# A change to a kernel

A Trainium2 kernel in Tile for eight cores. Each change is traced through the code before it is run; then its result is given, and at the end why.

## The inputs

From the reference program:

~~~python
D_MODEL = 2048
BATCH = 1
SEQ = 512
DEPTH = 1
CHUNK = 64
D_MIX = D_MODEL
D_REC = D_MIX // 2
REC_BLOCKS = 8
REC_BLOCK_W = D_REC // REC_BLOCKS
CONV_W = 4
LRU_C = 8.0
D_ATT = D_MIX - D_REC
HEAD_DIM = 128
N_HEADS = D_ATT // HEAD_DIM
Q_BLOCK = 128
D_FF = -(-8 * D_MODEL // (3 * 256)) * 256
D_IN = 2 * D_REC + 3 * D_ATT + N_HEADS
EPS = 1e-6
kernel_name = "hymba_rglru_fox_adaln_block"
_drawn_inputs = setup_float32
def setup_float32(seed: int = 0) -> dict:
    key = jax.random.key(0)
    ks = jax.random.split(key, 24)
    f32 = jnp.float32
    nrm = lambda k, shape, s: jax.random.normal(k, shape, f32) * s
    a0 = jax.random.uniform(ks[10], (DEPTH, D_REC), f32, 0.9, 0.999)
    return {
        'x': jax.random.normal(ks[0], (BATCH, SEQ, D_MODEL), f32),
        'c': jax.random.normal(ks[1], (BATCH, D_MODEL), f32),
        'w_ada': nrm(ks[2], (DEPTH, D_MODEL, 6 * D_MODEL), 0.5 * D_MODEL ** -0.5),
        'b_ada': nrm(ks[3], (DEPTH, 6 * D_MODEL), 0.02),
        'g_mix': 1.0 + nrm(ks[4], (DEPTH, D_MODEL), 0.02),
        'w_in': nrm(ks[5], (DEPTH, D_MODEL, D_IN), D_MODEL ** -0.5),
        'conv_w': nrm(ks[6], (DEPTH, CONV_W, D_REC), CONV_W ** -0.5),
        'conv_b': nrm(ks[7], (DEPTH, D_REC), 0.02),
        'w_gate_a': nrm(ks[8], (DEPTH, REC_BLOCKS, REC_BLOCK_W, REC_BLOCK_W), REC_BLOCK_W ** -0.5),
        'b_gate_a': nrm(ks[9], (DEPTH, D_REC), 0.02),
        'w_gate_x': nrm(ks[11], (DEPTH, REC_BLOCKS, REC_BLOCK_W, REC_BLOCK_W), REC_BLOCK_W ** -0.5),
        'b_gate_x': nrm(ks[12], (DEPTH, D_REC), 0.02),
        'lru_logit': jnp.log(a0) - jnp.log1p(-a0),
        'b_forget': 2.0 + nrm(ks[13], (DEPTH, N_HEADS), 0.5),
        'g_q': 1.0 + nrm(ks[14], (DEPTH, HEAD_DIM), 0.02),
        'g_k': 1.0 + nrm(ks[15], (DEPTH, HEAD_DIM), 0.02),
        'g_out_rec': 1.0 + nrm(ks[16], (DEPTH, D_REC), 0.02),
        'g_out_att': 1.0 + nrm(ks[17], (DEPTH, D_ATT), 0.02),
        'w_out': nrm(ks[18], (DEPTH, D_MIX, D_MODEL), D_MIX ** -0.5),
        'g_ffn': 1.0 + nrm(ks[19], (DEPTH, D_MODEL), 0.02),
        'w_up': nrm(ks[20], (DEPTH, D_MODEL, 2 * D_FF), D_MODEL ** -0.5),
        'w_down': nrm(ks[21], (DEPTH, D_FF, D_MODEL), D_FF ** -0.5),
    }
def setup_float32(seed=0):
    import zlib
    import numpy as np
    out = dict(_drawn_inputs(seed))
    spreads = {}
    factors = {'g_mix': 8.0,
     'conv_b': 5.128,
     'b_gate_a': 25.655,
     'b_gate_x': 24.035,
     'g_q': 8.0,
     'g_k': 8.0,
     'g_out_rec': 25.243,
     'g_out_att': 24.831,
     'g_ffn': 8.0}
    for name, (base, spread) in spreads.items():
        noise = np.random.default_rng([zlib.crc32(name.encode()), seed]).standard_normal(out[name].shape)
        drawn = base * np.exp(spread * noise) if base else spread * noise
        out[name] = __import__('jax').numpy.asarray(drawn.astype(out[name].dtype))
    for name, factor in factors.items():
        out[name] = (out[name] * factor).astype(out[name].dtype)
    return out
def setup_inputs():
    return {k: jnp.asarray(v).astype(jnp.bfloat16) for k, v in setup_float32(0).items()}
~~~

## The kernel

This version passes the check below. Parts that the changes do not touch are left out, as marked.

~~~python
import concourse.bass as bass
import concourse.tile as tile
from concourse import mybir
from concourse.masks import make_causal_mask, make_identity
BF = mybir.dt.bfloat16
F32 = mybir.dt.float32
AF = mybir.ActivationFunctionType
OP = mybir.AluOpType
AX = mybir.AxisListType
ALL8 = ("core_a", "core_b", "hbm")
GROUPS = [list(range(8))]
D = 2048
SEQ = 512
CH = 256
NCH = SEQ // CH
TPC = CH // 128
KT = D // 128
FFL = 704
NFT = 5
EPS = 1e-6
DEPTH = 4
def input_shard_spec():
# ... lines 23 to 28 stand in the diff
        "g_out_rec": (None, ALL8),
        "g_out_att": (None, ALL8),
        "g_ffn": (None, ALL8),
        "b_forget": (None, ALL8),
        "w_gate_a": (None, ALL8, None, None),
        "w_gate_x": (None, ALL8, None, None),
        "w_out": (None, None, ALL8),
        "w_down": (None, None, ALL8),
    }
def kernel(tc: tile.TileContext, ins: dict, outs: list) -> None:
    nc = tc.nc
    out = outs[0]
    V, S, PE, G = nc.vector, nc.scalar, nc.tensor, nc.gpsimd
    def gather(dst, src, pat, sizes=None):
        with tc.collective(replica_groups=GROUPS, shared_outs=[dst], sems=1) as cc:
            (recv,) = cc.sems
            inc = cc.remote_dma_broadcast_einops(dst, src, remote_sem=recv, repeat=pat, sizes=sizes)
            cc.wait_inc(recv, inc, acquire=[dst])
    chain = []
    def sync_on(i, on, why):
        tc.add_manual_dep(i.ins, on.ins.name,
                          mybir.DependencyInfo(mybir.DependencyClass.Sync, mybir.DependencyReason.DATA), reason=why)
    def load(dst, src, after=None):
        i = nc.sync.dma_start(out=dst, in_=src)
        if len(chain) >= DEPTH:
            sync_on(i, chain[-DEPTH], "bound the loads in flight")
        if after is not None:
            sync_on(i, after, "keep the queue short for an exchange")
        chain.append(i)
        return i
    def load4(dst, src, after=None):
        for h in range(4):
            load(dst[:, 4 * h:4 * h + 4, :], src[:, 4 * h:4 * h + 4, :], after)
    ET = mybir.EngineType
    S.preload_act_table_set("natural_log_exp_and_others")
    with tc.manual_schedule(engines={ET.PE, ET.Pool, ET.SP}), \
         tc.sbuf_pool(name="big", bufs=1) as big, \
         tc.sbuf_pool(name="cst", bufs=1) as cst, \
         tc.sbuf_pool(name="wk", bufs=1) as wk, \
         tc.psum_pool(name="ps", bufs=1) as ps:
        pid = nc.sync.partition_id()
        pid_g = nc.gpsimd.partition_id()
        ident = cst.tile([128, 128], BF, name="ident")
        make_identity(nc, ident[:])
        identf = cst.tile([128, 128], F32, name="identf")
        V.tensor_copy(out=identf[:], in_=ident[:])
        mask = cst.tile([128, 128], BF, name="mask")
        make_causal_mask(nc, mask[:], mask_val=-1e30)
        onesb = cst.tile([128, 128], BF, name="onesb")
        V.memset(onesb[:], 1.0)
        onesf = cst.tile([128, 128], F32, name="onesf")
        V.memset(onesf[:], 1.0)
        epsb = cst.tile([128, 1], F32, name="epsb")
        V.memset(epsb[:], EPS)
        oneb = cst.tile([128, 1], F32, name="oneb")
# ... lines 84 to 123 stand in the diff
        G.dma_start(out=bf_b[:], in_=ins["b_forget"][0:1, 0:1].to_broadcast([128, 1]))
        wga = cst.tile([128, 128], BF, name="wga")
        wgx = cst.tile([128, 128], BF, name="wgx")
        G.dma_start(out=wga[:], in_=ins["w_gate_a"][0, 0])
        G.dma_start(out=wgx[:], in_=ins["w_gate_x"][0, 0])
        wa2 = [big.tile([128, 16, 2, 256], BF, name="wa2a", tag="ova"), big.tile([128, 16, 2, 256], BF, name="wa2b", tag="ovb")]
# ... lines 130 to 145 stand in the diff
            for r in range(8):
                base = r * FFL
                load(wdn[:, r * 5:r * 5 + 5, :], ins["w_down"][0, base:base + 640].rearrange("(i p) n -> p i n", p=128))
            for r in range(8):
                base = r * FFL
                load(wdn[16 * r:16 * r + 16, 40:44, :], ins["w_down"][0, base + 640:base + 704].rearrange("(a p) n -> p a n", p=16))
            return wdn
        def rstd_from(dst, ss, n, w):
            t = wk.tile([128, w], F32, name="rst_t", bufs=2)
            S.activation(out=t[:], in_=ss, func=AF.Ln, bias=epsb[:], scale=1.0 / n)
            S.activation(out=dst, in_=t[:], func=AF.Exp, scale=-0.5)
        ce = cst.tile([128, 16], F32, name="ce")
        V.tensor_scalar(out=ce[:], in0=c_s[:], scalar1=-40.0, scalar2=None, op0=OP.max)
        S.activation(out=ce[:], in_=ce[:], func=AF.Exp, scale=-1.0)
        V.tensor_scalar(out=ce[:], in0=ce[:], scalar1=1.0, scalar2=None, op0=OP.add)
        V.reciprocal(out=ce[:], in_=ce[:])
        V.tensor_tensor(out=ce[:], in0=ce[:], in1=c_s[:], op=OP.mult)
# ... lines 163 to 187 stand in the diff
        rb = [cst.tile([128, CH], F32, name=f"rb{c}") for c in range(NCH)]
        def bc_x(c):
            pb = ps.tile([128, CH], F32, name="prb", tag="mm", bufs=5)
            for j in range(TPC):
                dg = wk.tile([128, 128], F32, name="dg", bufs=2)
# ... lines 193 to 228 stand in the diff
        cw = lambda i: col2[:, i:i + 1]
        CONVB, BGA, BGX, LRU, GREC, GATT, GQ, GK, GFF, BADA = 4, 5, 6, 7, 8, 9, 10, 11, 12, 14
        sp = cst.tile([128, 4], F32, name="sp")
        S.activation(out=sp[:, 0:1], in_=cw(LRU), func=AF.Abs)
        S.activation(out=sp[:, 1:2], in_=sp[:, 0:1], func=AF.Exp, scale=-1.0)
        S.activation(out=sp[:, 2:3], in_=sp[:, 1:2], func=AF.Ln, bias=oneb[:])
        V.tensor_scalar(out=sp[:, 3:4], in0=cw(LRU), scalar1=-1.0, scalar2=0.0, op0=OP.mult, op1=OP.max)
        V.tensor_tensor(out=sp[:, 3:4], in0=sp[:, 3:4], in1=sp[:, 2:3], op=OP.add)
        nsp = cst.tile([128, 2], F32, name="nsp")
        V.tensor_scalar(out=nsp[:, 0:1], in0=sp[:, 3:4], scalar1=-8.0, scalar2=None, op0=OP.mult)
        V.tensor_scalar(out=nsp[:, 1:2], in0=sp[:, 3:4], scalar1=-16.0, scalar2=None, op0=OP.mult)
        gqs = cst.tile([128, 1], F32, name="gqs")
        V.tensor_scalar(out=gqs[:], in0=cw(GQ), scalar1=cw(GK), scalar2=128 ** -0.5, op0=OP.mult, op1=OP.mult)
        bfc = cst.tile([128, 1], F32, name="bfc")
        V.tensor_copy(out=bfc[:], in_=bf_b[:])
        cws = cst.tile([128, 1], F32, name="cws")
        V.tensor_reduce(out=cws[:], in_=col2[:, 0:4], axis=AX.X, op=OP.add)
        qn = cst.tile([128, SEQ], F32, name="qn")
        kn = cst.tile([128, SEQ], F32, name="kn")
        vs = cst.tile([128, 4, 128], BF, name="vs")
        ncum = cst.tile([1, SEQ], F32, name="ncum")
        xrb = cst.tile([128, 3 + SEQ], F32, name="xrb")
        hrec = cst.tile([128, SEQ], F32, name="hrec")
        yS = [cst.tile([128, CH + 4], F32, name=f"yS{c}") for c in range(NCH)]
# ... lines 253 to 259 stand in the diff
            V.tensor_tensor(out=q0[:], in0=p[:], in1=rb[c][:], op=OP.mult)
            return q0
        bias = cst.tile([128, 8], F32, name="bias")
        BQ, BK, BV, BX, BY, BVG, CBX, FB = range(8)
        def shift_bias(off, col):
            pb = ps.tile([128, 2], F32, name="pbias", tag="sm", bufs=1)
            for k in range(KT):
                PE.matmul(pb[:], win[:, k, off:off + 128], sh1b[:, k, :], start=(k == 0), stop=(k == KT - 1))
            V.tensor_reduce(out=bias[:, col:col + 1], in_=pb[:], axis=AX.X, op=OP.add)
        bc = lambda i: bias[:, i:i + 1]
        def norm_a(q0, b):
            sq = wk.tile([128, CH], BF, name="sq", tag="b1", bufs=4)
            S.activation(out=sq[:], in_=q0[:], func=AF.Square, bias=b)
            return sq
        def norm_b(c, q0, sq, b, g, dst):
            sl = slice(c * CH, c * CH + CH)
            pb = ps.tile([128, CH], F32, name="pb", tag="mm", bufs=5)
            PE.matmul(pb[:], onesb[:], sq[:], start=True, stop=True)
            ln = wk.tile([128, CH], F32, name="lnq", tag="f1", bufs=9)
            S.activation(out=ln[:], in_=pb[:], func=AF.Ln, bias=epsb[:], scale=1.0 / 128)
            S.activation(out=ln[:], in_=ln[:], func=AF.Exp, scale=-0.5)
            V.scalar_tensor_tensor(out=dst[:, sl], in0=q0[:], scalar=b, in1=ln[:], op0=OP.add, op1=OP.mult)
            if g is not None:
# ... lines 283 to 296 stand in the diff
            PE.matmul(pb[:], onesf[:], fs[:], start=True, stop=True)
            V.tensor_tensor(out=bc(FB), in0=pb[:], in1=bfc[:], op=OP.add)
        def forget(c):
            sl = slice(c * CH, c * CH + CH)
            z = zt[c]
            za = wk.tile([128, TPC], F32, name="za", bufs=2)
            S.activation(out=za[:], in_=z[:], func=AF.Abs)
            S.activation(out=za[:], in_=za[:], func=AF.Exp, scale=-1.0)
            S.activation(out=za[:], in_=za[:], func=AF.Ln, bias=oneb[:])
            lf = wk.tile([128, TPC], F32, name="lf", bufs=2)
            V.scalar_tensor_tensor(out=lf[:], in0=z[:], scalar=0.0, in1=za[:], op0=OP.min, op1=OP.subtract)
            return lf
        def forget_b(c, lf):
            sl = slice(c * CH, c * CH + CH)
            pr = ps.tile([1, CH], F32, name="pr", tag="sm", bufs=1)
            for j in range(TPC):
                PE.transpose(pr[0:1, j * 128:j * 128 + 128], lf[:, j:j + 1], identf[:])
            V.tensor_tensor_scan(out=ncum[0:1, sl], data0=onesf[0:1, 0:1].to_broadcast([1, CH]), data1=pr[:],
                                 initial=(0.0 if c == 0 else ncum[0:1, c * CH - 1:c * CH]), op0=OP.mult, op1=OP.subtract)
# ... lines 316 to 325 left out
        def put_ss(c, j, sq):
            pq = ps.tile([128, TPC], F32, name="pq", tag="sm", bufs=1)
            for t in range(TPC):
                PE.matmul(pq[:, t:t + 1], sq[:, t * 128:t * 128 + 128], onesb[:, 0:1], start=True, stop=True)
            ssv = yS[c][:, CH:CH + 4]
            V.tensor_copy(out=ssv[:, j * TPC:(j + 1) * TPC], in_=pq[:])
        def scores(c):
            res = []
            for j in range(TPC):
                qt = c * TPC + j
                kl = (qt + 1) * 128
                sc = ps.tile([128, SEQ], F32, name="sc", tag="mm", bufs=5)
                PE.matmul(sc[:, 0:kl], qn[:, qt * 128:qt * 128 + 128], kn[:, 0:kl], start=True, stop=False)
                PE.matmul(sc[:, 0:kl], onesf[0:1, :], ncum[0:1, 0:kl], start=False, stop=False)
                PE.matmul(sc[:, kl - 128:kl], ident[:], mask[:], start=False, stop=True)
                mx = wk.tile([128, 1], F32, name="mx", bufs=2)
                V.tensor_reduce(out=mx[:], in_=sc[:, 0:kl], axis=AX.X, op=OP.max, negate=True)
                pr = wk.tile([128, SEQ], BF, name="prob", bufs=2)
                sm = wk.tile([128, 1], F32, name="sm_", bufs=2)
                S.activation(out=pr[:, 0:kl], in_=sc[:, 0:kl], func=AF.Exp, bias=mx[:], accum_out=sm[:])
                res.append((kl, pr, sm))
            return res
        def values(c, res):
            pts = []
            for j, (kl, pr, sm) in enumerate(res):
                V.reciprocal(out=sm[:], in_=sm[:])
                V.tensor_scalar(out=pr[:, 0:kl], in0=pr[:, 0:kl], scalar1=sm[:], scalar2=None, op0=OP.mult)
                n = kl // 128
                tp = ps.tile([128, 4, 128], BF, name="tpp", tag="tp", bufs=2)
                for kt in range(n):
                    PE.transpose(tp[:, kt, :], pr[:, kt * 128:kt * 128 + 128], ident[:])
                pT = wk.tile([128, 4, 128], BF, name="pT", bufs=2)
                V.tensor_copy(out=pT[:, 0:n, :], in_=tp[:, 0:n, :])
                pts.append((n, pT))
            return pts
        def values_b(c, pts):
            py = ps.tile([128, CH], F32, name="py", tag="mm", bufs=5)
            for j, (n, pT) in enumerate(pts):
                for kt in range(n):
                    PE.matmul(py[:, j * 128:j * 128 + 128], vs[:, kt, :], pT[:, kt, :], start=(kt == 0), stop=(kt == n - 1))
            return put_y(c, 1, py[:], cw(GATT), bc(BV), bc(BVG))
# ... lines 367 to 373 stand in the diff
            u = wk.tile([128, CH], F32, name="u", tag="u", bufs=1)
            S.activation(out=u[:], in_=xrb[:, 3 + o:3 + o + CH], func=AF.Identity, scale=cw(3), bias=bc(CBX))
            for k in range(3):
                V.scalar_tensor_tensor(out=u[:], in0=xrb[:, o + k:o + k + CH], scalar=cw(k), in1=u[:], op0=OP.mult, op1=OP.add)
            ub = wk.tile([128, CH], BF, name="ub", tag="b1", bufs=4)
            S.copy(out=ub[:], in_=u[:])
            return u, ub
        def rec_gates(c, ub):
            pg = ps.tile([128, 2, CH], F32, name="pg", tag="mm", bufs=5)
            PE.matmul(pg[:, 0, :], wga[:], ub[:], start=True, stop=True)
            PE.matmul(pg[:, 1, :], wgx[:], ub[:], start=True, stop=True)
            e = wk.tile([128, 2, CH], F32, name="e", bufs=1)
            for i in range(2):
                V.tensor_scalar(out=e[:, i, :], in0=pg[:, i, :], scalar1=cw(BGA + i), scalar2=-40.0, op0=OP.add, op1=OP.max)
            S.activation(out=e[:], in_=e[:], func=AF.Exp, scale=-1.0)
            S.activation(out=e[:], in_=e[:], func=AF.Ln, bias=oneb[:])
            return e
        def rec_gates_b(e):
            r = wk.tile([128, CH], F32, name="r", tag="f1", bufs=9)
            S.activation(out=r[:], in_=e[:, 0, :], func=AF.Exp, scale=-1.0)
            m = wk.tile([128, CH], F32, name="m", tag="f1", bufs=9)
# ... lines 395 to 402 left out
        def rec_gelu_a(c):
            pyr = proj(c, YO)
            if c == 0:
                shift_bias(YO, BY)
            y1 = unscale(c, pyr, "y1")
            V.tensor_scalar(out=y1[:], in0=y1[:], scalar1=bc(BY), scalar2=None, op0=OP.add)
            return y1
        def rec_gelu_b(y1):
            y2 = wk.tile([128, CH], F32, name="y2", tag="f1", bufs=9)
            S.activation(out=y2[:], in_=y1[:], func=AF.Square)
            V.tensor_scalar(out=y2[:], in0=y2[:], scalar1=0.044715 * 1.5957691216057308, scalar2=1.5957691216057308, op0=OP.mult, op1=OP.add)
            V.tensor_tensor(out=y2[:], in0=y2[:], in1=y1[:], op=OP.mult)
            V.tensor_scalar(out=y2[:], in0=y2[:], scalar1=-40.0, scalar2=None, op0=OP.max)
            return y2
        def rec_gelu_c(y1, y2):
            S.activation(out=y2[:], in_=y2[:], func=AF.Exp, scale=-1.0)
            S.activation(out=y2[:], in_=y2[:], func=AF.Ln, bias=oneb[:])
            S.activation(out=y2[:], in_=y2[:], func=AF.Exp, scale=-1.0)
            V.tensor_tensor(out=y2[:], in0=y2[:], in1=y1[:], op=OP.mult)
            return y2
        def rec_scan(c, u, a, m):
            o = c * CH
            sl = slice(o, o + CH)
            V.tensor_tensor(out=u[:], in0=u[:], in1=m[:], op=OP.mult)
            V.tensor_tensor_scan(out=hrec[:, sl], data0=a[:], data1=u[:], initial=(0.0 if c == 0 else hrec[:, o - 1:o]),
                                 op0=OP.mult, op1=OP.add)
        def rec_out(c, y2):
            V.tensor_tensor(out=y2[:], in0=y2[:], in1=hrec[:, c * CH:c * CH + CH], op=OP.mult)
            return put_y(c, 0, y2[:], cw(GREC))
# ... lines 432 to 434 left out
        def ada_vec(s):
            mp = ps.tile([128, 2, 2], F32, name="m2p", tag="sm", bufs=1)
            for j in range(2):
                for k in range(16):
                    PE.matmul(mp[:, j, :], wa2[s // 2][:, k, s % 2, j * 128:j * 128 + 128], cact[:, k, :],
                              start=(k == 0), stop=(k == 15))
            mv = m2[:, 2 * s:2 * s + 2]
            V.tensor_reduce(out=mv, in_=mp[:], axis=AX.X, op=OP.add)
            V.tensor_tensor(out=mv, in0=mv, in1=col2[:, BADA + 2 * s:BADA + 2 * s + 2], op=OP.add)
            if s == 2:
                V.scalar_tensor_tensor(out=s2[:], in0=mv, scalar=1.0, in1=col2[:, GFF:GFF + 2], op0=OP.add, op1=OP.mult)
        def ada_row(s):
            if True:
                pbc = ps.tile([128, 2, 128], F32, name="pbc", tag="mm", bufs=5)
                for j in range(2):
                    dg = wk.tile([128, 128], F32, name="dg", bufs=2)
# ... lines 451 to 457 stand in the diff
            return yr_
        def out_proj(c, yr_):
            ssr = wk.tile([128, 2 * TPC], F32, name="ssr", bufs=2)
            V.tensor_reduce(out=ssr[:], in_=yr_[:, :, CH:CH + 4].rearrange("p r c -> p c r"), axis=AX.X, op=OP.add)
            rs = wk.tile([128, 2 * TPC], F32, name="rsy", bufs=2)
            rstd_from(rs[:], ssr[:], 1024, 2 * TPC)
            ss2 = wk.tile([128, TPC], F32, name="ss2", bufs=2)
            first = []
            for t in range(TPC):
                tt = c * TPC + t
                po = ps.tile([128, 2, 256], F32, name="po", tag="mm", bufs=5)
                for j in range(2):
                    for r in range(8):
                        mi = PE.matmul(po[:, j, :], yr_[:, r, 0:CH].bitcast(BF)[:, j * CH + t * 128:j * CH + t * 128 + 128], wo[:, j * 8 + r, :],
                                       start=(r == 0), stop=(r == 7))
                        first.append(mi)
                w0 = wk.tile([128, 256], F32, name="w0", tag="f1", bufs=9)
                S.activation(out=w0[:], in_=po[:, 0, :], func=AF.Copy, scale=rs[:, t:t + 1])
                V.scalar_tensor_tensor(out=w0[:], in0=po[:, 1, :], scalar=rs[:, TPC + t:TPC + t + 1], in1=w0[:], op0=OP.mult, op1=OP.add)
                V.tensor_tensor(out=w0[:], in0=w0[:], in1=gtb[:, 0, :], op=OP.mult)
                V.tensor_tensor(out=x1[:, tt, :], in0=w0[:], in1=xs[:, tt, :], op=OP.add)
                jk = wk.tile([128, 256], BF, name="jk", tag="b1", bufs=4)
                S.activation(out=jk[:], in_=x1[:, tt, :], func=AF.Square, accum_out=ss2[:, t:t + 1])
            s2r = wk.tile([128, 8, TPC], F32, name="s2r", bufs=2)
            gather(s2r[:], ss2[:], "R p c -> S p R c")
            return s2r, first[0]
        def ffn_in(c, s2r):
            s2s = wk.tile([128, TPC], F32, name="s2s", bufs=2)
            V.tensor_reduce(out=s2s[:], in_=s2r[:].rearrange("p r c -> p c r"), axis=AX.X, op=OP.add)
            r2 = wk.tile([128, TPC], F32, name="r2", bufs=2)
            rstd_from(r2[:], s2s[:], D, TPC)
            xns = []
            for t in range(TPC):
                tt = c * TPC + t
                xn = wk.tile([128, 256], BF, name="xn2", bufs=2)
                V.tensor_scalar(out=xn[:], in0=x1[:, tt, :], scalar1=r2[:, t:t + 1], scalar2=None, op0=OP.mult)
# ... lines 494 to 499 stand in the diff
                    sent = PE.transpose(tp[:, j, t * 128:t * 128 + 128], xn[:, j * 128:j * 128 + 128], ident[:])
            for j in range(2):
                V.tensor_scalar(out=h2S[c][:, j, :], in0=tp[:, j, :], scalar1=s2[:, j:j + 1], scalar2=m2[:, 2 + j:3 + j],
                                op0=OP.mult, op1=OP.add)
            h2 = big.tile([128, 8, 2, CH], BF, name="h2R", tag="hT", bufs=2)
            gather(h2[:], h2S[c][:], "R p j c -> S p R j c")
            return h2, sent
        act = {}
        def up_proj(c, h2, table):
            aS = [wk.tile([128, 3, CH], BF, name="aSa"), wk.tile([128, 2, CH], BF, name="aSb")]
            aH = wk.tile([64, CH], BF, name="aH")
            aR = big.tile([128, NFT * 8 * CH], BF, name="aR", tag=("ova", "ovb")[c])
# ... lines 512 to 514 left out
            def mm(cols):
                p = ps.tile([128, CH], F32, name="pu", tag="mm", bufs=5)
                for k in range(KT):
                    PE.matmul(p[:], cols(k), h2[:, k // 2, k % 2, :], start=(k == 0), stop=(k == KT - 1))
# ... lines 519 to 543 left out
            V.tensor_tensor(out=aH[:], in0=sg[0:64, :], in1=ph[64:128, :], op=OP.mult)
            gather(aRv[1], aS[1][:], "R p i c -> S p R i c")
            gather(aRH[:], aH[:], "R (a p) c -> S (R p) a c", {"a": 4, "p": 16})
            yield
        def down_proj(c, aR, aRH):
            for t in range(TPC):
                tt = c * TPC + t
                pd = ps.tile([128, 256], F32, name="pd", tag="mm", bufs=5)
                sl = slice(t * 128, t * 128 + 128)
                n = 0
                for i in range(NFT):
                    for r in range(8):
                        PE.matmul(pd[:], aR[i // 3][:, r, i % 3, sl], wdn[:, r * 5 + i, :], start=(n == 0), stop=False)
                        n += 1
                for a in range(4):
                    PE.matmul(pd[:], aRH[:, a, sl], wdn[:, 40 + a, :], start=False, stop=(a == 3))
                o = wk.tile([128, 256], F32, name="o", tag="f1", bufs=9)
                V.tensor_tensor(out=o[:], in0=pd[:], in1=gtb[:, 1, :], op=OP.mult)
                ob = wk.tile([128, 256], BF, name="ob", tag="b1", bufs=4)
                V.tensor_tensor(out=ob[:], in0=o[:], in1=x1[:, tt, :], op=OP.add)
# ... lines 564 to 571 stand in the diff
            return q0, norm_a(q0, bc(BQ))
        def kproj(c):
            pk = proj(c, KO)
            if c == 0:
                shift_bias(KO, BK)
            k0 = unscale(c, pk)
            return k0, norm_a(k0, bc(BK))
        def qnorm(c, q):
            norm_b(c, *q, bc(BQ), gqs[:], qn)
        def knorm(c, k):
            norm_b(c, *k, bc(BK), None, kn)
        def row_scale(c):
# ... lines 584 to 646 stand in the diff
            next(up0)
            pts = values(1, res)
            a, m = rec_gates_b(e)
            y2 = rec_gelu_b(y1)
            next(up0)
            satt = values_b(1, pts)
# ... lines 653 to 670 stand in the diff
                pass
        for i, _ in enumerate(up_proj(1, h2b, True)):
            if i == 0:
                ada_vec(3)
            if i == 1:
                ada_row(3)
        down_proj(0, *act[0])
        down_proj(1, *act[1])
~~~

## The check

Each version is built for the chip and then run in the instruction-level simulator with its race detector on. The run must end, and the outputs must be finite and agree with the reference within bounds. A version can fail by a data race, a semaphore race, a deadlock, NaN or inf, wrong values, a read of memory that it has not written, or a refusal by the build. The simulator fills memory that was never written with NaN and refuses most reads of bytes that still belong to an earlier tile. Tile gives a tile its slot at its first write; tiles of one tag take their slots in the order in which the code first writes them, while other ready work may be reordered; a deadlock over slots is found when the kernel is built. The race detector takes semaphore waits and drains, with what follows from them, as order. Queue order serves between TensorE's matmuls and transposes, except in the row-tile case below; on another engine it does not order a compute instruction's write after an earlier compute instruction's read, whatever the distance. It also counts as data races, when nothing orders them, two engines on one PSUM bank and 32-partition quadrant, reads included; two matmuls from different row tiles of one tiling mode into one bank and quadrant; and two Pool instructions in which different Q7 cores both read or both write the same 16 partitions, the cores being counted from each operand's start partition. A wait on an engine's compute instruction covers its earlier compute instructions. Most reads of SBUF or PSUM bytes last written under another tensor's name are refused, padding included.

## Change 1, to the kernel above

~~~diff
--- before.py
+++ after.py
@@ -23,6 +23,7 @@
     return {
         "conv_w": (None, None, ALL8),
         "conv_b": (None, ALL8),
+        "g_mix": (None, ALL8),
         "b_gate_a": (None, ALL8),
         "b_gate_x": (None, ALL8),
         "lru_logit": (None, ALL8),
@@ -84,40 +85,31 @@
         V.memset(oneb[:], 1.0)
         c_s = cst.tile([128, 16], BF, name="c_s")
         S.dma_start(out=c_s[:], in_=ins["c"][0].rearrange("(p k) -> p k", k=16))
-        v1 = cst.tile([48, 128], BF, name="v1")
-        S.dma_start(out=v1[0:32, :], in_=ins["b_ada"][0, 0:4096].rearrange("(r c) -> r c", c=128))
-        S.dma_start(out=v1[32:48, :], in_=ins["g_mix"][0].rearrange("(r c) -> r c", c=128))
+        bada_v = ins["b_ada"][0].rearrange("(s r c) -> s r c", s=6, c=128)
+        v1 = cst.tile([6, 128], BF, name="v1")
+        G.dma_start(out=v1[0:2, :], in_=bada_v[1, bass.ds(pid_g * 2, 2), :])
+        G.dma_start(out=v1[2:4, :], in_=ins["g_mix"][0].rearrange("(r c) -> r c", c=128))
+        G.dma_start(out=v1[4:6, :], in_=bada_v[0, bass.ds(pid_g * 2, 2), :])
         v2 = cst.tile([22, 128], BF, name="v2")
         S.dma_start(out=v2[0:4, :], in_=ins["conv_w"][0])
         for i, nm in enumerate(["conv_b", "b_gate_a", "b_gate_x", "lru_logit", "g_out_rec", "g_out_att", "g_q", "g_k"]):
             S.dma_start(out=v2[4 + i:5 + i, :], in_=ins[nm][0:1, :])
-        xview = ins["x"][0].rearrange("(t p) d -> t p d", p=128)
-        xch = [big.tile([128, TPC, D], BF, name="xch", tag="xt", bufs=2) for _ in range(NCH)]
-        xt = [xch[t // TPC][:, t % TPC, :] for t in range(4)]
         wada = ins["w_ada"][0].rearrange("(p k) (s n) -> p k s n", k=16, s=6)
         xs = cst.tile([128, 4, 256], BF, name="xs")
         load(xs[:], ins["x"][0].rearrange("(t p) d -> p t d", p=128)[:, :, bass.ds(pid * 256, 256)])
         wa1 = big.tile([128, 16, 2, 256], BF, name="wa1", tag="ovb")
-        for s in range(2):
+        def load_wa1(s):
             load4(wa1[:, :, s, :], wada[:, :, s, bass.ds(pid * 256, 256)])
-        for t in range(TPC):
-            load(xt[t], xview[t])
+        load_wa1(1)
         win_v = ins["w_in"][0].rearrange("(k p) n -> p k n", p=128)
         win = big.tile([128, 16, 641], BF, name="win", tag="ovc")
         QO, KO, VO, FO, XO, YO = 0, 128, 256, 384, 385, 513
-        def load_win(off, base):
-            load4(win[:, :, off:off + 128], win_v[:, :, bass.ds(pid * 128 + base, 128)])
+        def load_win(off, base, after=None):
+            load4(win[:, :, off:off + 128], win_v[:, :, bass.ds(pid * 128 + base, 128)], after)
         with nc.allow_non_contiguous_dma(reason="one forget column"):
             load(win[:, :, FO:FO + 1], win_v[:, :, bass.ds(pid + 5120, 1)])
         load_win(XO, 0)
-        load_win(QO, 2048)
-        load_win(KO, 3072)
-        load_win(VO, 4096)
-        load_win(YO, 1024)
-        for t in range(TPC, 4):
-            load(xt[t], xview[t])
         G.dma_start(out=v2[12:14, :], in_=ins["g_ffn"][0].rearrange("(r c) -> r c", c=128))
-        bada_v = ins["b_ada"][0].rearrange("(s r c) -> s r c", s=6, c=128)
         for i in range(4):
             G.dma_start(out=v2[14 + 2 * i:16 + 2 * i, :], in_=bada_v[2 + i, bass.ds(pid_g * 2, 2), :])
         bf_b = cst.tile([128, 1], BF, name="bf_b")
@@ -130,16 +122,11 @@
         def load_wa2(s, after=None):
             load4(wa2[s // 2][:, :, s % 2, :], wada[:, :, 2 + s, bass.ds(pid * 256, 256)], after)
         wo = big.tile([128, 16, 256], BF, name="wo")
-        load_wa2(0)
-        load4(wo[:], ins["w_out"][0].rearrange("(k p) n -> p k n", p=128))
-        load_wa2(1)
-        load_wa2(2)
         wup = big.tile([128, 16, 2, FFL], BF, name="wup")
         wup_v = ins["w_up"][0].rearrange("(k p) (s n) -> p k s n", p=128, s=2)
         def load_up(lo, hi, after=None, halves=(0, 1)):
             for s in halves:
                 load4(wup[:, :, s, lo:hi], wup_v[:, :, s, bass.ds(pid * FFL + lo, hi - lo)], after)
-        load_up(0, 256)
         whf = cst.tile([128, 16, 128], BF, name="whf")
         def load_down():
             wdn = big.tile([128, 44, 256], BF, name="wdn", tag="ovc")
@@ -163,25 +150,55 @@
         cact = cst.tile([128, 16, 2], BF, name="cact")
         V.tensor_copy(out=cact[:, :, 0], in_=ce[:])
         V.tensor_tensor(out=cact[:, :, 1], in0=ce[:], in1=cact[:, :, 0], op=OP.subtract)
-        m1s = cst.tile([128, 8], F32, name="m1s")
+        hS = [cst.tile([128, CH + 4], F32, name=f"hS{c}", tag=f"hs{c}", bufs=1) for c in range(NCH)]
+        hT = [big.tile([128, 8, CH + 4], F32, name="hT", tag="hT", bufs=2) for _ in range(NCH)]
+        V.memset(hS[1][:, CH:CH + 4], 0.0)
+        x1 = cst.tile([128, 4, 256], F32, name="x1")
         for t in range(4):
             jk = wk.tile([128, 256], BF, name="jk", tag="b1", bufs=4)
-            S.activation(out=jk[:], in_=xs[:, t, :], func=AF.Square, accum_out=m1s[:, 4 + t:5 + t])
-        m1p = ps.tile([128, 4, 2], F32, name="m1p", tag="sm", bufs=1)
-        for s in range(2):
+            S.activation(out=jk[:], in_=xs[:, t, :], func=AF.Square, accum_out=hS[0][:, CH + t:CH + t + 1])
+        pt = ps.tile([128, 128], BF, name="pt", tag="tp", bufs=2)
+        PE.transpose(pt[:, 0:6], v1[:], ident[0:6, 0:6])
+        col1 = cst.tile([128, 6], F32, name="col1")
+        V.tensor_copy(out=col1[:], in_=pt[:, 0:6])
+        xp = ps.tile([128, 2, 2, CH], BF, name="xp", tag="tp", bufs=2)
+        for c in range(NCH):
+            for j in range(2):
+                for t in range(TPC):
+                    PE.transpose(xp[:, c, j, t * 128:t * 128 + 128], xs[:, c * TPC + t, j * 128:j * 128 + 128], ident[:])
+        def gemv1(s):
+            mp = ps.tile([128, 2, 2], F32, name="m1p", tag="sm", bufs=1)
             for j in range(2):
                 for k in range(16):
-                    PE.matmul(m1p[:, 2 * s + j, :], wa1[:, k, s, j * 128:j * 128 + 128], cact[:, k, :],
-                              start=(k == 0), stop=(k == 15))
-        V.tensor_reduce(out=m1s[:, 0:4], in_=m1p[:], axis=AX.X, op=OP.add)
-        m1r = cst.tile([128, 8, 8], F32, name="m1r")
-        gather(m1r[:], m1s[:], "R p c -> S p R c")
-        pt = ps.tile([128, 128], BF, name="pt", tag="tp", bufs=2)
-        PE.transpose(pt[:, 0:48], v1[:], ident[0:48, 0:48])
-        col1 = cst.tile([128, 48], F32, name="col1")
-        V.tensor_copy(out=col1[:], in_=pt[:, 0:48])
-        hT = [big.tile([128, KT, CH], BF, name="hT", tag="hT", bufs=2) for _ in range(NCH)]
-        x1 = cst.tile([128, 4, 256], F32, name="x1")
+                    PE.matmul(mp[:, j, :], wa1[:, k, s, j * 128:j * 128 + 128], cact[:, k, :], start=(k == 0), stop=(k == 15))
+            mv = wk.tile([128, 2], F32, name="mv", bufs=2)
+            V.tensor_reduce(out=mv[:], in_=mp[:], axis=AX.X, op=OP.add)
+            return mv
+        mv = gemv1(1)
+        s1 = cst.tile([128, 2], F32, name="s1")
+        V.tensor_tensor(out=s1[:], in0=mv[:], in1=col1[:, 0:2], op=OP.add)
+        V.scalar_tensor_tensor(out=s1[:], in0=s1[:], scalar=1.0, in1=col1[:, 2:4], op0=OP.add, op1=OP.mult)
+        def send_h(c):
+            hv = hS[c][:, 0:CH].bitcast(BF)
+            S.activation(out=hv[:, 0:CH], in_=xp[:, c, 0, :], func=AF.Copy, scale=s1[:, 0:1])
+            return V.tensor_scalar(out=hv[:, CH:2 * CH], in0=xp[:, c, 1, :], scalar1=s1[:, 1:2], scalar2=None, op0=OP.mult)
+        with tc.high_priority():
+            sent = send_h(0)
+            gather(hT[0][:], hS[0][:], "R p c -> S p R c")
+        load_win(QO, 2048, sent)
+        load_wa1(0)
+        load_win(KO, 3072)
+        load_win(YO, 1024)
+        load_win(VO, 4096)
+        last_w = chain[-2]
+        load_wa2(0)
+        load4(wo[:], ins["w_out"][0].rearrange("(k p) n -> p k n", p=128))
+        load_wa2(1)
+        load_wa2(2)
+        load_up(0, 256)
+        def hk(c, k, lo=0, hi=CH):
+            o = (k % 2) * CH
+            return hT[c][:, k // 2, 0:CH].bitcast(BF)[:, o + lo:o + hi]
         ssx = cst.tile([128, 4], F32, name="ssx")
         rsx4 = cst.tile([128, 4], F32, name="rsx4")
         rsx = [rsx4[:, c * TPC:c * TPC + TPC] for c in range(NCH)]
@@ -193,36 +210,7 @@
                 V.tensor_scalar(out=dg[:], in0=identf[:], scalar1=rsx[c][:, j:j + 1], scalar2=None, op0=OP.mult)
                 PE.matmul(pb[:, j * 128:j * 128 + 128], onesf[:], dg[:], start=True, stop=True)
             return pb
-        def tr_x(c, kq, tag="tp"):
-            tp = ps.tile([128, 4, CH], BF, name="tpx", tag=tag, bufs={"tp": 2, "mm": 5}[tag])
-            for j in range(TPC):
-                for k in range(4):
-                    PE.transpose(tp[:, k, j * 128:j * 128 + 128],
-                                 xt[c * TPC + j][:, (kq * 4 + k) * 128:(kq * 4 + k + 1) * 128], ident[:])
-            return tp
-        def mod_x(c, kq, tp):
-            for i in range(4):
-                k = kq * 4 + i
-                if i == 3 or (i == 1 and kq % 2):
-                    S.activation(out=hT[c][:, k, :], in_=tp[:, i, :], func=AF.Copy, scale=s1[:, k:k + 1])
-                else:
-                    V.tensor_scalar(out=hT[c][:, k, :], in0=tp[:, i, :], scalar1=s1[:, k:k + 1], scalar2=None, op0=OP.mult)
-        tpx = [tr_x(0, kq, ("tp", "mm")[kq // 2]) for kq in range(4)]
-        sh1 = cst.tile([128, 16], F32, name="sh1")
-        s1 = cst.tile([128, 16], F32, name="s1")
-        V.tensor_tensor(out=s1[:].rearrange("p (r j) -> p r j", j=2), in0=m1r[:, :, 2:4],
-                        in1=col1[:, 16:32].rearrange("p (r j) -> p r j", j=2), op=OP.add)
-        V.scalar_tensor_tensor(out=s1[:], in0=s1[:], scalar=1.0, in1=col1[:, 32:48], op0=OP.add, op1=OP.mult)
-        V.tensor_reduce(out=ssx[:], in_=m1r[:, :, 4:8].rearrange("p r c -> p c r"), axis=AX.X, op=OP.add)
-        rstd_from(rsx4[:], ssx[:], D, 4)
-        for kq in range(4):
-            mod_x(0, kq, tpx[kq])
-        V.tensor_tensor(out=sh1[:].rearrange("p (r j) -> p r j", j=2), in0=m1r[:, :, 0:2],
-                        in1=col1[:, 0:16].rearrange("p (r j) -> p r j", j=2), op=OP.add)
-        sh1b = cst.tile([128, 16, 2], BF, name="sh1b")
-        V.tensor_copy(out=sh1b[:, :, 0], in_=sh1[:])
-        V.tensor_tensor(out=sh1b[:, :, 1], in0=sh1[:], in1=sh1b[:, :, 0], op=OP.subtract)
-        pt = ps.tile([128, 128], BF, name="pt", tag="tp", bufs=2)
+        pt = ps.tile([128, 128], BF, name="pt", tag="sm", bufs=1)
         PE.transpose(pt[:, 0:22], v2[:], ident[0:22, 0:22])
         col2 = cst.tile([128, 22], F32, name="col2")
         V.tensor_copy(out=col2[:], in_=pt[:, 0:22])
@@ -253,7 +241,7 @@
         def proj(c, off):
             p = ps.tile([128, CH], F32, name="pp", tag="mm", bufs=5)
             for k in range(KT):
-                PE.matmul(p[:], win[:, k, off:off + 128], hT[c][:, k, :], start=(k == 0), stop=(k == KT - 1))
+                PE.matmul(p[:], win[:, k, off:off + 128], hk(c, k), start=(k == 0), stop=(k == KT - 1))
             return p
         def unscale(c, p, name="q0"):
             q0 = wk.tile([128, CH], F32, name=name, tag="f1", bufs=9)
@@ -283,14 +271,20 @@
                 V.tensor_scalar(out=dst[:, sl], in0=dst[:, sl], scalar1=g, scalar2=None, op0=OP.mult)
         zt = [cst.tile([128, TPC], F32, name=f"zt{c}") for c in range(NCH)]
         def vproj(c, j):
-            p = ps.tile([128, 129], F32, name="pv", tag="mm", bufs=5)
+            p = ps.tile([128, 128], F32, name="pv", tag="mm", bufs=5)
             for k in range(KT):
-                PE.matmul(p[:], hT[c][:, k, j * 128:j * 128 + 128], win[:, k, VO:VO + 129], start=(k == 0), stop=(k == KT - 1))
-            V.tensor_scalar(out=zt[c][:, j:j + 1], in0=p[:, 128:129], scalar1=rsx[c][:, j:j + 1], scalar2=bc(FB), op0=OP.mult, op1=OP.add)
-            S.activation(out=vs[:, c * TPC + j, :], in_=p[:, 0:128], func=AF.Copy, scale=rsx[c][:, j:j + 1])
+                PE.matmul(p[:], hk(c, k, j * 128, j * 128 + 128), win[:, k, VO:VO + 128], start=(k == 0), stop=(k == KT - 1))
+            S.activation(out=vs[:, c * TPC + j, :], in_=p[:], func=AF.Copy, scale=rsx[c][:, j:j + 1])
+        def fproj(c):
+            p = ps.tile([128, TPC], F32, name="pf", tag="sm", bufs=1)
+            for j in range(TPC):
+                for k in range(KT):
+                    PE.matmul(p[:, j:j + 1], hk(c, k, j * 128, j * 128 + 128), win[:, k, FO:FO + 1], start=(k == 0), stop=(k == KT - 1))
+            V.tensor_tensor(out=zt[c][:], in0=p[:], in1=rsx[c], op=OP.mult)
+            V.tensor_scalar(out=zt[c][:], in0=zt[c][:], scalar1=bc(FB), scalar2=None, op0=OP.add)
         def shift_forget():
             fj = wk.tile([128, 16], F32, name="fj", bufs=1)
-            V.tensor_tensor(out=fj[:], in0=win[:, :, FO], in1=sh1[:], op=OP.mult)
+            V.tensor_tensor(out=fj[:], in0=win[:, :, FO], in1=sh1, op=OP.mult)
             fs = wk.tile([128, 1], F32, name="fs", bufs=1)
             V.tensor_reduce(out=fs[:], in_=fj[:], axis=AX.X, op=OP.add)
             pb = ps.tile([128, 1], F32, name="pbf", tag="sm", bufs=1)
@@ -367,7 +361,6 @@
         def rec_conv(c, px):
             o = c * CH
             if c == 0:
-                shift_bias(XO, BX)
                 V.tensor_scalar(out=xrb[:, 0:3], in0=bc(BX).to_broadcast([128, 3]), scalar1=-1.0, scalar2=None, op0=OP.mult)
                 V.scalar_tensor_tensor(out=bc(CBX), in0=bc(BX), scalar=cws[:], in1=cw(CONVB), op0=OP.mult, op1=OP.add)
             V.tensor_tensor(out=xrb[:, 3 + o:3 + o + CH], in0=px[:], in1=rb[c][:], op=OP.mult)
@@ -451,7 +444,7 @@
                     V.tensor_scalar(out=dg[:], in0=identf[:], scalar1=m2[:, 2 * s + j:2 * s + j + 1], scalar2=None, op0=OP.mult)
                     PE.matmul(pbc[:, j, :], onesf[:], dg[:], start=True, stop=True)
                 V.tensor_copy(out=gtb[:, s // 3, :], in_=pbc[:].rearrange("p a b -> p (a b)"))
-        h2S = [cst.tile([128, 2, CH], BF, name=f"h2S{c}") for c in range(NCH)]
+        h2S = {}
         def gather_y(c):
             yr_ = big.tile([128, 8, CH + 4], F32, name="yR", tag="xt", bufs=2)
             gather(yr_[:], yS[c][:], "R p c -> S p R c")
@@ -494,6 +487,7 @@
                 xns.append(xn)
             return xns
         def ffn_send(c, xns):
+            h2S[c] = cst.tile([128, 2, CH], BF, name=f"h2S{c}", tag=f"hs{c}", bufs=1)
             tp = ps.tile([128, 2, CH], BF, name="tph", tag="tp", bufs=2)
             for t, xn in enumerate(xns):
                 for j in range(2):
@@ -564,8 +558,8 @@
                 oR = big.tile([128, 8, 256], BF, name="oR", tag="xt", bufs=2)
                 gather(oR[:], ob[:], "R p c -> S p R c")
                 nc.sync.dma_start(out=out[0, tt * 128:tt * 128 + 128, :].rearrange("p (r c) -> p r c", c=256), in_=oR[:])
-        def qproj(c):
-            pq = proj(c, QO)
+        def qproj(c, pq=None):
+            pq = proj(c, QO) if pq is None else pq
             if c == 0:
                 shift_bias(QO, BQ)
             q0 = unscale(c, pq)
@@ -584,63 +578,74 @@
             prb = bc_x(c)
             S.copy(out=rb[c][:], in_=prb[:])
         px = proj(0, XO)
+        V.tensor_reduce(out=ssx[:], in_=hT[0][:, :, CH:CH + 4].rearrange("p r c -> p c r"), axis=AX.X, op=OP.add)
+        rstd_from(rsx4[:], ssx[:], D, 4)
         row_scale(0)
+        row_scale(1)
+        pq = proj(0, QO)
+        mv = gemv1(0)
+        sh1o = cst.tile([128, 2], F32, name="sh1o")
+        V.tensor_tensor(out=sh1o[:], in0=mv[:], in1=col1[:, 4:6], op=OP.add)
+        sh1 = cst.tile([128, 8, 2], F32, name="sh1")
+        gather(sh1[:], sh1o[:], "R p c -> S p R c")
+        sh1 = sh1[:].rearrange("p r j -> p (r j)")
+        sh1b = cst.tile([128, 16, 2], BF, name="sh1b")
+        V.tensor_copy(out=sh1b[:, :, 0], in_=sh1)
+        V.tensor_tensor(out=sh1b[:, :, 1], in0=sh1, in1=sh1b[:, :, 0], op=OP.subtract)
+        shift_bias(XO, BX)
         u, ub = rec_conv(0, px)
-        q = qproj(0)
-        row_scale(1)
+        q = qproj(0, pq)
+        shift_forget()
         k = kproj(0)
         e = rec_gates(0, ub)
         qnorm(0, q)
-        shift_forget()
-        vproj(0, 0)
+        fproj(0)
         knorm(0, k)
         a, m = rec_gates_b(e)
+        forget_b(0, forget(0))
+        y1 = rec_gelu_a(0)
+        res = scores(0)
+        y2 = rec_gelu_b(y1)
+        pts = values(0, res)
+        rec_gelu_c(y1, y2)
+        rec_scan(0, u, a, m)
+        srec = rec_out(0, y2)
+        vproj(0, 0)
         vproj(0, 1)
         shift_bias(VO, BV)
         V.tensor_tensor(out=bc(BVG), in0=bc(BV), in1=cw(GATT), op=OP.mult)
-        y1 = rec_gelu_a(0)
-        forget_b(0, forget(0))
-        tpx = [tr_x(1, kq) for kq in range(2)]
-        res = scores(0)
-        y2 = rec_gelu_b(y1)
-        rec_gelu_c(y1, y2)
-        for kq in range(2):
-            mod_x(1, kq, tpx[kq])
-        tpx = [tr_x(1, kq, "mm") for kq in range(2, 4)]
+        put_ss(0, 0, srec)
         with tc.high_priority():
-            pts = values(0, res)
             satt = values_b(0, pts)
             put_ss(0, 1, satt)
-            rec_scan(0, u, a, m)
-            srec = rec_out(0, y2)
-            put_ss(0, 0, srec)
-            yr0 = gather_y(0)
+        sync_on(send_h(1), last_w, "keep the queue for the weights")
+        gather(hT[1][:], hS[1][:], "R p c -> S p R c")
+        yr0 = gather_y(0)
         with tc.manual_schedule(engines={ET.DVE, ET.Activation}):
-            for kq in range(2, 4):
-                mod_x(1, kq, tpx[kq - 2])
+            px = proj(1, XO)
+            u, ub = rec_conv(1, px)
+            q = qproj(1)
+            k = kproj(1)
             ada_vec(0)
-            px = proj(1, XO)
+            qnorm(1, q)
+            fproj(1)
             ada_row(0)
-            u, ub = rec_conv(1, px)
             s2r, got = out_proj(0, yr0)
             load_up(256, 512, got, (0,))
-            q = qproj(1)
-            k = kproj(1)
+            knorm(1, k)
+            lf = forget(1)
+            vproj(1, 0)
+            vproj(1, 1)
             ada_vec(1)
             ada_vec(2)
             xns = ffn_in(0, s2r)
-            qnorm(1, q)
-            vproj(1, 0)
-            vproj(1, 1)
-            h2a, sent = ffn_send(0, xns)
+            forget_b(1, lf)
+            y1 = rec_gelu_a(1)
+            h2a, sent =            h2a, sent = ffn_send(0, xns)
             load_up(256, 512, sent, (1,))
             load_up(512, 704)
             load_wa2(3)
             wdn = load_down()
-            knorm(1, k)
-            lf = forget(1)
-            y1 = rec_gelu_a(1)
-            forget_b(1, lf)
             e = rec_gates(1, ub)
             res = scores(1)
             up0 = up_proj(0, h2a, False)
@@ -653,18 +658,19 @@
             rec_scan(1, u, a, m)
             rec_gelu_c(y1, y2)
             srec = rec_out(1, y2)
+            next(up0)
+            next(up0)
             next(up0)
             put_ss(1, 0, srec)
             put_ss(1, 1, satt)
             yr1 = gather_y(1)
             for s in range(2):
                 G.tensor_copy(out=whf[:, :, 64 * s:64 * s + 64], in_=wup[:, :, s, 640:704])
-            for _ in range(3):
-                next(up0)
+            next(up0)
+            next(up0)
             s2r, _ = out_proj(1, yr1)
             next(up0)
             xns = ffn_in(1, s2r)
-            next(up0)
             next(up0)
             h2b, _ = ffn_send(1, xns)
             for _ in up0:
~~~

### Trace

**Step 1. The diff, hunk by hunk.**
- Spec: `g_mix` becomes sharded over eight cores.
- Loads: `v1` shrinks to [6,128] on Pool; `xch` (tag `xt`) goes; `wa1` (tag `ovb`) loads half 1 first; most `win` loads move down.
- The `wa2`, `wo` and `wup` loads move below.
- New `hS` (tags `hs0`, `hs1`), `hT` as [128,8,260] F32 (tag `hT`), PSUM `xp` (tag `tp`), `gemv1`, `send_h`, two gathers of h, `hk`.
- `tr_x`, `mod_x` and `m1r` go; the second `pt` moves to tag `sm`.
- `proj`, `vproj` and the new `fproj` read through `hk`.
- `shift_bias(XO, BX)` moves out of `rec_conv`.
- `h2S` is made late, in tags `hs0`, `hs1`.
- The main sequence is reordered, with a gather of `sh1` and moved `next(up0)` calls.

**Step 2. `v1` and `col1`.** Does each row hold what its reader takes? Rows 0:2 take `bada_v[1, pid_g*2 ..]`, rows 2:4 the local 256 values of `g_mix` as two rows of 128, rows 4:6 `bada_v[0, ...]`. Without the spec line, `g_mix` would give 16 rows; with it, 2. All six rows are written before `PE.transpose(pt[:, 0:6], v1[:], ident[0:6, 0:6])`. The count of six bf16 elements is even, so the paired-slot rule for 2-byte transposes in the Trainium skill's PSUM page does no harm. `s1` uses 0:2 and 2:4; `sh1o` uses 4:6. The meanings agree.

**Step 3. `wa1` read in halves.** Could `gemv1(1)` read unwritten bytes? It reads `wa1[:, k, 1, ...]`, which `load_wa1(1)` wrote. `gemv1(0)` reads half 0, loaded after `sent`. Each j group runs start to stop before the next starts in the same bank, so a cleared bit hurts no open group.

**Step 4. Bytes of `hS`.** In `hS[0]`, columns 256..259 come from four `accum_out` writes and columns 0..255 from `send_h(0)`: bf16 0..255 by ScalarE, 256..511 by VectorE. In `hS[1]` the last four come from `V.memset(hS[1][:, CH:CH + 4], 0.0)`. All 260 columns exist before each gather. Both engines read the bank of `xp`; it is one tensor, and Tile serializes same-bank pairs within a tensor.

**Step 5. Indices of `hk`.** For k=0: rank 0, offset 0. For k=7: rank 3, offset 256, so columns 3*256+128 = 896 = 7*128. For k=15: rank 7, offset 256, column 1920. `win` row k*128+p matches. For `vproj` with j=1 the slice is o+128..o+256, inside the half. `ssx` reduces `hT[0][:, :, 256:260]` over ranks and gets all four token tiles, so `row_scale(1)` is legitimate before `hT[1]` arrives.

**Step 6. `sh1`.** The gathered [128,8,2] flattens to k = 2r+j, the index that `shift_bias` uses. The name is rebound to an access pattern, and `shift_forget` takes `in1=sh1` without brackets, called after the rebinding. `sh1b` is written before the first `shift_bias(XO, BX)`, which precedes `rec_conv(0, px)`. `BX` is therefore ready for `xrb[:, 0:3]` and `CBX`.

**Step 7. SP order against slot `ovb`.** `load_wa2(2)` writes `wa2b`, which needs `wa1` released, hence `gemv1(0)` on TensorE. Does that close a cycle? TensorE before it runs `proj(0, XO)`, `row_scale` and `proj(0, QO)`, needing `hT[0]`, XO and QO; `gemv1(0)` needs `load_wa1(0)`. All stand earlier on SP. QO waits on `send_h(0)`, which needs only half 1, `v1` and `xs`. No cycle. `load_down` takes `win`'s slot after its last reader in program order, `rec_gelu_a(1)`, so it is easier than before.

**Step 8. `sync_on(send_h(1), last_w)`.** `last_w` is `chain[-2]` right after VO, so a VO piece. That load depends on earlier loads and `sent` only, never on `send_h(1)`. No cycle.

**Step 9. PSUM tags.** In `tp`, `pt` frees after `col1` while `xp` stays until `send_h(1)`. `values(0)` needs two `tpp` tiles: the first takes the free slot. The second takes it again after the `pT` copy, or waits for `send_h(1)`, which step 8 shows independent of `values(0)`. In `mm`, `px`, two `prb` and `pq` make four of five, and `rec_conv` frees `px` before `pk` matters. In `sm`, each tile is evacuated by VectorE from inputs already available.

**Step 10. `fproj`.** Two single-column groups per tile run one after the other. VectorE reads one PSUM and one SBUF input. `bc(FB)` comes from `shift_forget`, called before `fproj(0)`.

**Step 11. SBUF tags.** In `hT`, the third tile `h2a` needs readers of `hT[0]` done; `vproj(0, 1)` is the last and comes well before. `h2S[c]` (1024 B) follows `hS[c]` (1040 B) after its gather, and both j are written before being sent. In `b1`, chunk 1 holds `ub`, the k square and two `jk`, four of four; `jk` has no reader and frees at once. In `f1`, the printed live set stays under nine. `u` with one slot: `rec_scan(0)` precedes `rec_conv(1)`. Growth in space is small, since `m1r` and the old `h2S` go.

**Step 12. Attention order.** `forget_b(0)`, `qnorm(0)` and `knorm(0)` precede `scores(0)`; `vproj(0)` and `BVG` precede `values_b(0)`. In chunk 1, `knorm(1)` and `forget_b(1, lf)` precede `scores(1)`. Both `put_ss(0, ...)` precede `gather_y(0)`.

**Step 13. `next(up0)` and `whf`.** Visible calls before the `whf` copies go from three to five; the total stays nine. Could the fifth stage read `whf` unwritten? Nine calls did not exhaust the generator, so it has at least nine yields. The printed tail, with `ph` and `aH`, ends the generator. The reading line is left out; five of nine or more does not reach an end stage. A small doubt remains.

**Step 14. The odd line.** `h2a, sent =            h2a, sent = ffn_send(0, xns)` is a chained assignment in Python; one call, both targets get the same pair. Harmless.

**Step 15. Weighing.** No fault was established. The riskiest new access is the `hk` read of gathered bytes, closed by `gather(hT[0][:], hS[0][:], "R p c -> S p R c")` over fully written `hS`. Next is the unseen `whf` read. The forecast is a pass.

Verdict before the run: it passes the check (chance of passing: 80 in 100).

### Result

The version passed the check.

## Why change 1 passed

A near version read memory that it had not written, or went out of bounds:

~~~text
concourse.bass_interp.WorkerFailure: Worker process crashed during simulation: 5 (exit code 1)
Worker 5 raised RuntimeError: Attempt to read data for sbuf tensor hS1_188 (id: 30) accessed memory that's partially uninitialized
~~~

From that version to this one:

~~~diff
--- before.py
+++ after.py
@@ -153,4 +153,5 @@
         hS = [cst.tile([128, CH + 4], F32, name=f"hS{c}", tag=f"hs{c}", bufs=1) for c in range(NCH)]
         hT = [big.tile([128, 8, CH + 4], F32, name="hT", tag="hT", bufs=2) for _ in range(NCH)]
+        V.memset(hS[1][:, CH:CH + 4], 0.0)
         x1 = cst.tile([128, 4, 256], F32, name="x1")
         for t in range(4):
~~~

The place most likely to break was the four trailing columns of `hS[1]`. The tile is [128, CH + 4] = 260 columns, and `gather(hT[1][:], hS[1][:], "R p c -> S p R c")` sends all 260. `send_h(1)` fills only `hS[c][:, 0:CH].bitcast(BF)`: ScalarE the first 256 bf16 values, VectorE the second 256. The sums of squares for all four token tiles go to `hS[0][:, CH + t:CH + t + 1]`, so, the memset apart, no compute instruction gives a value to columns 256..259 of `hS[1]`. No printed line reads those columns of `hT[1]` either, since `hk` stays in 0:CH and `ssx` reduces `hT[0]`; the send itself still reads them.

`V.memset(hS[1][:, CH:CH + 4], 0.0)` is the one line that differs from the near version, whose message names `hS1_188` as "partially uninitialized". It writes exactly those four columns, and Tile orders it before the send as a write of the same tile.

The deciding rule is the check's: most reads of memory not written are refused, and a whole-tile send reads its padding. The message shows it. `hS[0]` is covered by the four `accum_out` writes.

On a chip. No chip run of this version is shown, and a pass in the simulator leaves that open.

The trace in hindsight. Step 4 decided it: it names the memset as the writer of the last four columns and concludes all 260 exist before each gather. Steps 5 and 6 recount correctly: k=15 gives rank 7, column 1920, and index 2r+j.

Step 7 is false in two details: `send_h(0)` also needs `cact`, made from `c_s`, which the ScalarE queue loads, and `hT[0]` comes from a gather of `hS[0]`, not from a load on SP. Neither waits for `load_wa2(2)`, so its conclusion of no cycle survives.

Step 11's "chunk 1 holds `ub`, the k square and two `jk`, four of four" leaves out the q square, which is also allocated from `b1` before `out_proj`. The count stands, because `qnorm(1, q)` frees the q square before `out_proj`, while the k square lives on until `knorm(1, k)`.

Step 13 rested on left-out lines of `up_proj`, and its doubt about `whf` is settled for the simulator by the pass. Step 11's `f1` count covers only the printed allocations; any in the left-out lines were not counted.

To carry over. When a tile is widened with extra columns and sent whole by a gather, check for each copy of the tile that something writes the extra columns, even where the receiver never uses them.
